# A change to a kernel

A Trainium2 kernel in raw Bass. Each change is traced through the code before it is run; then its result is given, and at the end why.

## The inputs

From the reference program:

~~~python
D_MODEL = 1024
BATCH = 1
SEQ = 256
DEPTH = 1
MLA_HEADS = 8
MLA_Q_RANK = 384
MLA_KV_RANK = 256
MLA_NOPE = 64
MLA_ROPE = 32
MLA_V = 64
MLA_SCALE = 1.0 / math.sqrt(MLA_NOPE + MLA_ROPE)
ROPE_THETA = 10000.0
FOX_HEADS = 8
FOX_DIM = 64
FOX_SCALE = 1.0 / math.sqrt(FOX_DIM)
D_FF = 2816
CONV_WIDTH = 3
BLOCK_Q = 128
EPS = 1e-6
N_ADA = 6
IN_SPLITS = (
    MLA_Q_RANK,
    MLA_KV_RANK,
    MLA_ROPE,
    FOX_HEADS * FOX_DIM,
    FOX_HEADS * FOX_DIM,
    FOX_HEADS * FOX_DIM,
    FOX_HEADS,
    D_MODEL,
    D_MODEL,
)
D_IN = sum(IN_SPLITS)
IN_OFFSETS = tuple(int(v) for v in np.cumsum(IN_SPLITS)[:-1])
D_MIX = D_MODEL
D_CONV = D_MIX // 2
D_ATTN = D_MIX - D_CONV
CONV_GROUPS = 8
HEAD_DIM = 64
V_DIM = 2 * HEAD_DIM
N_HEADS = D_ATTN // V_DIM
Q_WIDTH = N_HEADS * 2 * HEAD_DIM
D_IN_2 = 3 * D_CONV + 2 * Q_WIDTH + N_HEADS * V_DIM
Q_BLOCK = 128
N_EXPERT_GROUPS = 4
EXPERTS_PER_GROUP = 8
TOP_K = 2
D_EXPERT = D_MODEL // 2
_drawn_inputs = setup_inputs
def setup_inputs(seed=0):
    out = dict(first_inputs(seed))
    for name, value in second_inputs(seed + 1).items():
        if name != "x":
            out[name + "_2"] = value
    return out
def setup_inputs(seed=0):
    import zlib
    import numpy as np
    out = dict(_drawn_inputs(seed))
    spreads = {}
    factors = {'q_norm_g': 3.365,
     'kv_norm_g': 2.671,
     'conv_b': 3.641,
     'q_norm_g_2': 2.728,
     'k_norm_g_2': 3.502,
     'lambda_k2_2': 3.998,
     'conv_out_g_2': 11.115,
     'attn_subln_g_2': 12.358,
     'ffn_norm_g_2': 5.17}
    for name, (base, spread) in spreads.items():
        noise = np.random.default_rng([zlib.crc32(name.encode()), seed]).standard_normal(out[name].shape)
        drawn = base * np.exp(spread * noise) if base else spread * noise
        out[name] = __import__('jax').numpy.asarray(drawn.astype(out[name].dtype))
    for name, factor in factors.items():
        out[name] = (out[name] * factor).astype(out[name].dtype)
    return out
~~~

## The kernel

This version passes the check below. Parts that the changes do not touch are left out, as marked.

~~~python
import math
from contextlib import ExitStack
import numpy as np
import concourse.bass as bass
from concourse import mybir
F32 = mybir.dt.float32
F32R = mybir.dt.float32r
I32 = mybir.dt.int32
ALU = mybir.AluOpType
ACT = mybir.ActivationFunctionType
AX_X = mybir.AxisListType.X
P = 128
SEQ = 256
TT = SEQ // P
D = 1024
# ... lines 16 to 32 left out
GROUPS, EPG, D_EXP = 4, 8, 512
EXPERTS = GROUPS * EPG
CAP = 64
PER_IT = 4
UP_A = 6
TURNS = EXPERTS // PER_IT
LG = GROUPS + EXPERTS
PAIRS = EXPERTS // 2
UNIT = 8 * D_EXP
# ... lines 42 to 47 stand in the diff
CHUNKS = 4
ROW = {}
_at = 0
for _name, _n in (("b_ada", 48), ("mix_g", 8), ("q_g", 3), ("kv_g", 2), ("ffn_g", 8), ("fin_g", 8),
                  ("attn_g2", 8), ("conv_w2", 12), ("conv_out_g2", 4), ("subln", 1), ("ffn_g2", 8),
                  ("qg2", 1), ("kg2", 1), ("lam", 4)):
    ROW[_name] = _at
# ... lines 55 to 64 left out
def dense_items():
# ... lines 66 to 78 left out
        c0, n = win[nm]
# ... lines 80 to 123 left out
    n_chunk = n_ada = at = 0
    loaded, last = [0] * 8, {}
    for it in items:
        loaded[it["slot"]] += 16
        it["loaded"] = loaded[it["slot"]]
        it["before"] = last.get(it["slot"])
        last[it["slot"]] = it
# ... lines 131 to 135 left out
        it["at"] = at
        at += P * it["kn"] * it["n"]
    return items, n_chunk, loaded, at
# ... lines 139 to 146 left out
def build(nc, t, out):
    ctx = ExitStack()
    sems = {}
    def S(name):
        if name not in sems:
            sems[name] = ctx.enter_context(nc.semaphore(name))
        return sems[name]
    def sb(name, shape, dt=F32):
        return ctx.enter_context(nc.sbuf_tensor(name, shape, dt))
    with ctx:
        ps = ctx.enter_context(nc.psum_tensor("ps", [P, 8, 512], F32))
        ring = sb("ring", [P, RING1, SLOT])
        work = sb("work", [P, 2 * SLOT])
        with nc.sbuf_tensor("wl", [P, CHUNKS, CHUNK], F32R) as wl:
            pass
        slot6 = sb("slot6", [P, SLOT])
        with nc.sbuf_tensor("wh", [P, CHUNKS, CHUNK], F32R) as wh:
            pass
        slot3 = sb("slot3", [P, SLOT])
        with nc.sbuf_tensor("hL", [P, KD, SEQ], F32R) as hL, nc.sbuf_tensor("hH", [P, KD, SEQ], F32R) as hH:
            pass
        slot7 = sb("slot7", [P, 2 * KD * SEQ])
        with nc.sbuf_tensor("under_y0", [P, 8 * SEQ], F32), nc.sbuf_tensor("y_tok0", [P, D], F32) as y_tok0:
            pass
        aH = sb("aH", [P, 12, SEQ], F32R)
        with nc.sbuf_tensor("under_y1", [P, 8 * SEQ], F32), nc.sbuf_tensor("y_tok1", [P, D], F32) as y_tok1:
# ... lines 173 to 175 left out
        with nc.sbuf_tensor("eH", [P, D], F32R) as eH, nc.sbuf_tensor("eL", [P, D], F32R) as eL, \
                nc.sbuf_tensor("pick1", [P, TT, 2 * P], F32R) as pick1, nc.sbuf_tensor("pick0", [P, TT, 2 * P], F32R) as pick0:
# ... lines 178 to 180 left out
        with nc.sbuf_tensor("under_pickT", [P, 1536], F32), nc.sbuf_tensor("pickT", [P, SEQ], F32R) as pickT:
# ... lines 182 to 279 left out
        sel = rt(TT, GROUPS, EPG)
        comb = sb("comb", [P, TT, EXPERTS + PER_IT])
        posm = sb("posm", [P, TT, EXPERTS + PER_IT])
# ... lines 283 to 292 left out
        eactT = wc[:, 1024:1536].rearrange("p (k n) -> p k n", k=4)
        w_slot = sb("w_slot", [P, 1])
        y_tok = [y_tok0, y_tok1]
        W = {k: t[k] for k in t}
        items, n_chunk, base_loaded, _ = dense_items()
# ... lines 298 to 307 left out
            else:
                split(f"om{(i - 12) // 2}", i % 2, i % 2 + 1)
        def unit(u):
            i = u % UNITS
            if i < 2:
                return work[:, UNIT * i:UNIT * i + UNIT]
# ... lines 314 to 329 stand in the diff
        def _(sp):
            sp.dma_start(colT[:], W["cols"]).then_inc(S("cols_loaded"), 16)
            for it in items:
                before = it["before"]
                if before and before["chunks"]:
                    sp.wait_ge(S("chunk_low"), before["c1"])
                elif before:
                    sp.wait_ge(S("ada_used"), before["ada"])
                n = it["kn"] * it["n"]
# ... lines 339 to 345 stand in the diff
            sp.wait_ge(S("chunk_low"), IT["bg"]["c1"])
            load_unit(2)
            sp.wait_ge(S("chunk_used"), IT["bg"]["c1"])
            load_unit(3)
            sp.wait_ge(S("chunk_low"), IT["w2o_attn"]["c1"])
            load_unit(4)
            sp.wait_ge(S("att_logits"), 2 * HEADS + 2 * N_HEADS2)
            sp.wait_ge(S("mix_low"), N_HEADS2 + 4)
            load_unit(5)
            sp.wait_ge(S("chunk_low"), n_chunk)
            load_unit(6)
            sp.wait_ge(S("chunk_used"), n_chunk)
            load_unit(7)
            load_unit(8)
            def rest_of_pass(used):
                for u in range(UNITS, PER_PASS):
                    sp.wait_ge(S("unit_used"), used + (u - UNITS + 1))
                    load_unit(u)
            rest_of_pass(0)
            sp.wait_ge(S("npass_ready"), 1)
            n = sp.value_load(npass[0:1, 0:1], min_val=1, max_val=SEQ // CAP)
            with sp.If(n > 1):
                with sp.Fori(1, n) as p:
                    used = p * PER_PASS
                    sp.wait_ge(S("unit_used"), used)
# ... lines 371 to 381 stand in the diff
            def link(ins):
                chain[0] += 1
                ins.then_inc(S("pool_chain"), 1)
                pool.wait_ge(S("pool_chain"), chain[0])
            nc.gpsimd.memset(tri_ones[:, 0:2 * P], 1.0).then_inc(S("pool_chain"), 1)
            nc.gpsimd.memset(mask[:], 0.0).then_inc(S("pool_chain"), 1)
# ... lines 388 to 429 left out
        def _(act):
# ... lines 431 to 435 left out
            def split(name, a=0, b=None):
                it = IT[name]
                for ci in range(a, len(it["chunks"]) if b is None else b):
                    c = it["c0"] + ci
                    if ci == 0:
                        act.wait_ge(S(f"slot{it['slot']}_loaded"), it["loaded"])
# ... lines 442 to 444 left out
                    nc.scalar.activation(wh[:, c % CHUNKS, 0:n], src, ACT.Copy).then_inc(S("chunk_high"), 1)
            def done(name):
                act.wait_ge(S("chunk_used"), IT[name]["c1"])
            act.dma_start(xT[:].rearrange("p k n -> p (k n)"), W["x"]).then_inc(S("x_loaded"), 16)
# ... lines 449 to 457 left out
            def norm_high(n, shift, k0=0, k1=KD):
                for k in range(k0, k1):
                    act.wait_ge(S("norm_t"), IN_BASE[n] + k + 1)
                    if shift is None:
                        ins = nc.scalar.activation(hH[:, k, :], n_t[:, k, :], ACT.Copy)
# ... lines 463 to 484 left out
            for i in range(2):
                nc.scalar.activation(fqT[:, 2 * i:2 * i + 2, :].rearrange("p a b -> p (a b)"), ps[:, IT["fq"]["acc"] + i, :],
                                     ACT.Copy, scale=FOX_SCALE).then_inc(S("fq_out"), 1)
# ... lines 488 to 490 left out
            for i in range(2):
                nc.scalar.activation(fkT[:, 2 * i:2 * i + 2, :].rearrange("p a b -> p (a b)"), ps[:, IT["fk"]["acc"] + i, :],
                                     ACT.Copy).then_inc(S("fk_out"), 1)
# ... lines 494 to 496 left out
            for j in range(5):
                act.wait_ge(S("lat_turned"), j // 2 + 1)
                g = colT[:, ROW["q_g"] + j:ROW["q_g"] + j + 1]
                nc.scalar.activation(aH[:, j, :], ps[:, 4 + j // 2, 256 * (j % 2):256 * (j % 2) + 256], ACT.Copy, scale=g)\
# ... lines 501 to 507 left out
            def uq_out(i):
                for tt in range(TT):
                    nc.scalar.activation(q_tok[:, tt, 4 * i:4 * i + 4, :].rearrange("p h n -> p (h n)"),
                                         ps[:, IT[f"uq{i}"]["acc"] + tt, 0:384], ACT.Copy).then_inc(S("uq_out"), 1)
            def ukv_out(i):
                for tt in range(TT):
# ... lines 514 to 516 left out
                    nc.scalar.activation(v_tok[:, tt, 256 * i:256 * i + 256].rearrange("p (h n) -> p h n", h=4),
                                         kv[:, :, NOPE:NOPE + VDIM], ACT.Copy).then_inc(S("ukv_out"), 1)
# ... lines 519 to 528 left out
            def gate_out(j):
# ... lines 530 to 532 left out
                for i in range(2):
                    nc.scalar.activation(sig[:, 4 * j + 2 * i:4 * j + 2 * i + 2, :].rearrange("p a b -> p (a b)"),
                                         ps[:, IT[f"g{j}"]["acc"] + i, :], ACT.Copy).then_inc(S("gate_out"), 1)
            split("g1", 0, 2)
            gate_out(0)
            for i in range(4):
                act.wait_ge(S("k_turned"), i + 1)
                nc.scalar.activation(kT[0:QK, 2 * i:2 * i + 2, :].rearrange("p a b -> p (a b)"), ps[0:QK, 6 + i % 2, :],
                                     ACT.Copy).then_inc(S("kT_out"), 1)
# ... lines 542 to 547 left out
            def turn_out(a):
# ... lines 549 to 551 left out
                nc.scalar.activation(pT[:, a % 2, :], ps[:, 4, 0:3 * P], ACT.Copy).then_inc(S("att_pT"), 1)
            def o_high(j):
                act.wait_ge(S("att_pv"), 2 * j + 2)
                nc.scalar.activation(aH[:, (j + 4) % 8, :], ps[:, 5 + j % 2, 0:SEQ], ACT.Copy).then_inc(S("o_high"), 1)
# ... lines 556 to 578 left out
            for m in range(KD):
# ... lines 580 to 582 left out
                nc.scalar.activation(hH[:, m, :], yF[:, m, :], ACT.Copy).then_inc(S("y_high"), 1)
# ... lines 584 to 601 left out
            def ff_high(j):
# ... lines 603 to 606 left out
                nc.scalar.activation(aH[:, k:k + 2, :], actF[:, j % 2], ACT.Copy).then_inc(S("ff_high"), 1)
# ... lines 608 to 628 left out
            for k in range(KD):
                act.wait_ge(S("xT_ready"), XT_BASE[2] + k + 1)
                nc.scalar.activation(hH[:, k, :], xT[:, k, :], ACT.Copy, scale=scale_2[:, k:k + 1]).then_inc(S("norm_high"), 1)
# ... lines 632 to 636 left out
            nc.scalar.activation(r12_sq_b, ps[:, 5, 0:SEQ], ACT.Copy).then_inc(S("r12_out"), 1)
# ... lines 638 to 648 left out
            for tt in range(TT):
                nc.scalar.activation(v2[:, tt, :], ps[:, IT["v2"]["acc"] + tt, :], ACT.Copy, scale=r12[:, tt:tt + 1])\
# ... lines 651 to 655 left out
            for i in range(2):
                nc.scalar.activation(cz[:, 2 * i:2 * i + 2, :].rearrange("p a b -> p (a b)"), ps[:, IT["xc"]["acc"] + i, :],
                                     ACT.Copy).then_inc(S("xc_out"), 1)
            for i in range(2):
                act.wait_ge(S("k2_turned"), i + 1)
                nc.scalar.activation(kT2[:, 2 * i:2 * i + 2, :].rearrange("p a b -> p (a b)"), ps[:, 6 + i, :], ACT.Copy,
                                     scale=colT[:, ROW["kg2"]:ROW["kg2"] + 1]).then_inc(S("kT2_out"), 1)
            N2 = 2 * N_HEADS2
            def turn_out2(h):
# ... lines 665 to 669 left out
                nc.scalar.activation(pT[:, h % 2, :], ps[:, 4, 0:3 * P], ACT.Copy).then_inc(S("diff_pT"), 1)
# ... lines 671 to 678 left out
            def high_o2(h):
                act.wait_ge(S("o2_turned"), h + 1)
                nc.scalar.activation(aH[:, 4 + h, :], ps[:, 5, 256 * (h % 2):256 * (h % 2) + 256], ACT.Copy,
# ... lines 682 to 684 left out
            for st in range(N2):
# ... lines 686 to 688 left out
                elif 5 <= st < 7:
# ... lines 690 to 698 left out
                if st == 4:
                    act.wait_ge(S("cg_out"), 2)
                    for m in range(4):
                        nc.scalar.activation(cy[:, m, :], cz[:, m, :], ACT.Copy, scale=colT[:, w2c + 8 + m:w2c + 9 + m])\
# ... lines 703 to 711 left out
            for m in range(4):
                act.wait_ge(S("mixF"), m + 1)
                nc.scalar.activation(aH[:, m, :], cy[:, m, :], ACT.Copy).then_inc(S("mix_high"), 1)
# ... lines 715 to 719 left out
            for i in range(4):
                nc.scalar.activation(y_tok[i // 2][:, 512 * (i % 2):512 * (i % 2) + 512], ps[:, i, :], ACT.Copy)\
                    .then_inc(S("y_sum"), 1)
            act.wait_ge(S("norm_rstd"), 5)
            for i in range(4):
                hf, tt = divmod(i, 2)
                nc.scalar.activation(hnH[:, tt, 512 * hf:512 * hf + 512], ps[:, 2 * tt + hf, :], ACT.Copy,
# ... lines 727 to 731 left out
            def gather_out(turn, i):
                act.wait_ge(S("gathered"), turn * 4 + (i + 1))
                for kk in range(2):
                    g2 = ROW["ffn_g2"] + 2 * i + kk
                    ins = nc.scalar.activation(xg[:, 2 * i + kk, :], ps[:, 6 + i % 2, SEQ * kk:SEQ * kk + SEQ], ACT.Copy,
                                               scale=colT[:, g2:g2 + 1])
                ins.then_inc(S("xg_out"), 1)
            def weight_out(pair):
                act.wait_ge(S("pick_turned"), pair + 1)
                for j in range(2):
# ... lines 742 to 773 stand in the diff
                return nc.tensor.matmul(o_, l, r, start=start, stop=stop, skip_group_check=True)
            def chunk(name, ci, xh, xl, by_token, banks=None, first=True, last=True, ready=None):
                it = IT[name]
                n = it["n"]
                b0 = it["acc"] if banks is None else banks
                main = n if n > 520 else min(n, 512)
                k0, kn = it["chunks"][ci]
                c = it["c0"] + ci
                pe.wait_ge(S("chunk_low"), c + 1)
                for kk in range(kn):
# ... lines 784 to 786 left out
                    st, sp_ = first and k == 0, last and k == it["kn"] - 1
                    h = wh[:, c % CHUNKS, kk * n:(kk + 1) * n]
                    l = wl[:, c % CHUNKS, kk * n:(kk + 1) * n]
                    if by_token:
                        for tt in range(TT):
                            ts = slice(tt * P, tt * P + P)
# ... lines 793 to 801 left out
                    else:
                        for m in range(n // P):
                            cs = slice(m * P, m * P + P)
                            o_ = ps[:, b0 + m // 2, 256 * (m % 2):256 * (m % 2) + 256]
                            mm(o_, h[:, cs], xh[:, k, :], st and m % 2 == 0, False)
                            mm(o_, h[:, cs], xl[:, k, :], False, False)
                            ins = mm(o_, l[:, cs], xh[:, k, :], False, sp_)
                ins.then_inc(S("chunk_used"), 1)
            def linear(name, xh, xl, by_token, banks=None, first=True, last=True, ready=None):
                for ci in range(len(IT[name]["chunks"])):
                    chunk(name, ci, xh, xl, by_token, banks, first, last, ready)
            def ada_part(third, i):
                it = IT[f"ada{third}{i}"]
                pe.wait_ge(S(f"slot{it['slot']}_loaded"), it["loaded"])
# ... lines 816 to 827 left out
            def norm_totals(n, bank):
                rows_n = 2 if n == 2 else 1
                for k in range(KD):
                    pe.wait_ge(S("norm_sq"), SQ_BASE[n] + k + 1)
                    ins = mm(ps[0:rows_n, bank, 0:SEQ], gain_sq[:, k, :] if n == 2 else ones[:, 0:1], n_sq[:, k, :],
                             k == 0, k == KD - 1)
                ins.then_inc(S("norm_sum"), 1)
            def norm_columns(n, count, bank):
                rows_n = 2 if n == 2 else 1
                pe.wait_ge(S("norm_row"), count)
                for tt in range(TT):
                    c0 = SEQ + rows_n * tt
                    ins = nc.tensor.transpose(ps[:, bank, c0:c0 + rows_n], n_row[0:rows_n, tt * P:tt * P + P],
                                              ident[0:rows_n, 0:rows_n])
                ins.then_inc(S("norm_turned"), 1)
            def norm_sums(n, count, bank):
                norm_totals(n, bank)
                norm_columns(n, count, bank)
            def norm_spread(ready, count, src, bank, c0=0):
                pe.wait_ge(S(ready), count)
                for tt in range(TT):
                    ins = mm(ps[:, bank, c0 + tt * P:c0 + tt * P + P], src[:, tt:tt + 1].to_broadcast([P, P]), ident[:],
# ... lines 850 to 908 left out
            for i in range(4):
                for src, bank, sem, free in ((q_tok, 4, "q_turned", "qT_out"), (k_tok, 6, "k_turned", "kT_out")):
# ... lines 911 to 941 left out
            def turn(a):
# ... lines 943 to 1046 left out
            for src, bank, ready, sem in ((qn, 4, "qn", "q2_turned"), (kn, 6, "kn", "k2_turned")):
# ... lines 1048 to 1059 left out
            def scores2(a):
# ... lines 1061 to 1063 left out
                r = slice(64 * c, 64 * c + 64)
# ... lines 1065 to 1084 left out
            def values2(h):
# ... lines 1086 to 1088 left out
                vs = slice(h * V2, h * V2 + V2)
# ... lines 1090 to 1154 left out
            pe.wait_ge(S("sel"), 1)
            s0, s1 = (sel[:, tt].rearrange("p g e -> p (g e)") for tt in range(TT))
# ... lines 1157 to 1161 left out
            def gather(parity, i):
                pick = pick_in[parity]
                for kk in range(2):
                    k = 2 * i + kk
                    o_ = ps[:, 6 + i % 2, 256 * kk:256 * kk + 256]
                    for tt in range(TT):
                        mm(o_, hnH[:, tt, k * P:k * P + P], pick[:, tt, :], kk == 0 and tt == 0, False)
                        ins = mm(o_, hnL[:, tt, k * P:k * P + P], pick[:, tt, :], False, tt == TT - 1)
                ins.then_inc(S("gathered"), 1)
            def slots_of(parity, r, e0):
                pick = pick_in[parity].bitcast(F32)
                for tt in range(TT):
                    mm(ps[:, 5, 256:258], pick[:, tt, P * r:P * r + P], comb[:, tt, e0:e0 + 2], tt == 0, tt == TT - 1)
                for tt in range(TT):
                    ins = nc.tensor.transpose(ps[:, 5, P * tt:P * tt + P], pick[:, tt, P * r:P * r + P], ident[:])
                ins.then_inc(S("pick_turned"), 1)
            def gate_or_up(p, part, q):
                for half in range(2):
                    u = PER_PAIR * q + 2 * part + half
                    pe.wait_ge(*unit_loaded(u, p))
                    w = unit(u)
                    for kk in range(4):
                        k = 4 * half + kk
                        if part == 0 and q % 2 == 0 and k % 2 == 0:
                            pe.wait_ge(S("xg_out"), p * (4 * TURNS) + (2 * q + k // 2 + 1))
                        for j in range(2):
                            c0 = 64 * (2 * (q % 2) + j)
# ... lines 1189 to 1242 stand in the diff
                            for j in range(2):
# ... lines 1244 to 1263 stand in the diff
            V = nc.vector
            def link(ins):
                chain[0] += 1
                ins.then_inc(S("dve_chain"), 1)
                dve.wait_ge(S("dve_chain"), chain[0])
            def split(name, a=0, b=None):
                it = IT[name]
                for ci in range(a, len(it["chunks"]) if b is None else b):
# ... lines 1272 to 1274 left out
                    V.tensor_tensor(wl[:, c % CHUNKS, 0:n], src, wh[:, c % CHUNKS, 0:n].bitcast(F32), ALU.subtract)\
# ... lines 1276 to 1278 left out
            def mean_sq(dst, src, width, sem):
                V.tensor_scalar(dst, src, 1.0 / width, EPS, ALU.mult, ALU.add).then_inc(S(sem), 1)
            def norm_mean(n, count, bank):
                rows_n = 2 if n == 2 else 1
                dve.wait_ge(S("norm_sum"), count)
                V.tensor_copy(n_row[0:rows_n, :], ps[0:rows_n, bank, 0:SEQ]).then_inc(S("norm_row"), 1)
                dve.wait_ge(S("norm_turned"), count)
                cols = ps[:, bank, SEQ:SEQ + rows_n * TT].rearrange("p (t r) -> p r t", t=TT)
                mean_sq(ms[:, 0:TT], cols[:, 0, :], D, "norm_ms")
                return cols
            def norm_apply(n, bc, scale, shift):
                def low(k):
                    dve.wait_ge(S("norm_high"), IN_BASE[n] + k + 1)
                    if shift is None:
                        ins = V.tensor_tensor(hL[:, k, :], n_t[:, k, :], hH[:, k, :].bitcast(F32), ALU.subtract)
                    else:
                        ins = V.scalar_tensor_tensor(out=hL[:, k, :], in0=n_t[:, k, :], scalar=shift[:, k:k + 1],
                                                     in1=hH[:, k, :].bitcast(F32), op0=ALU.add, op1=ALU.subtract)
# ... lines 1297 to 1318 left out
            link(V.tensor_scalar(trig[:, 1], trig[:, 1], magic, None, ALU.add))
            link(V.tensor_scalar(trig[:, 1], trig[:, 1], magic, None, ALU.subtract))
            cur = trig[:, 0]
            for part in two_pi_parts():
                link(V.scalar_tensor_tensor(out=trig[:, 2], in0=trig[:, 1], scalar=-part, in1=cur, op0=ALU.mult, op1=ALU.add))
# ... lines 1324 to 1336 left out
            V.tensor_scalar(trig[:, 4], trig[:, 1], -2.0, 1.0, ALU.mult, ALU.add).then_inc(S("rope_steps"), 1)
# ... lines 1338 to 1341 left out
            def ada_out(third):
# ... lines 1343 to 1346 left out
                link(V.tensor_tensor(dst, src, b, ALU.add))
# ... lines 1348 to 1350 left out
            V.scalar_tensor_tensor(out=scale_m[:], in0=adaT[:, SC_M:SC_M + KD], scalar=1.0,
                                   in1=colT[:, ROW["mix_g"]:ROW["mix_g"] + KD], op0=ALU.add, op1=ALU.mult)\
# ... lines 1353 to 1367 left out
            link(V.tensor_scalar(ms[:, 0:2], ssq[:, 0:2], 1.0 / Q_RANK, EPS, ALU.mult, ALU.add))
# ... lines 1369 to 1380 left out
            link(V.tensor_tensor(fz[:, 0], ps[:, 4, 0:TT * HEADS].rearrange("p (t h) -> p t h", t=TT),
                                 bf_b.unsqueeze(1).to_broadcast([P, TT, HEADS]), ALU.add))
# ... lines 1383 to 1387 left out
            for j in range(5):
                dve.wait_ge(S("lat_high"), min(2 * (j // 2) + 2, 5))
                g = colT[:, ROW["q_g"] + j:ROW["q_g"] + j + 1]
                V.scalar_tensor_tensor(out=aL[:, j, :], in0=ps[:, 4 + j // 2, 256 * (j % 2):256 * (j % 2) + 256], scalar=g,
                                       in1=aH[:, j, :].bitcast(F32), op0=ALU.mult, op1=ALU.subtract).then_inc(S("lat_low"), 1)
            dve.wait_ge(S("logf_steps"), 2)
            V.tensor_tensor(fz[:, 2], fz[:, 0], fz[:, 1], ALU.subtract).then_inc(S("logf_steps"), 1)
# ... lines 1395 to 1467 left out
            def o_low(j):
                dve.wait_ge(S("o_high"), j + 1)
                V.tensor_tensor(aL[:, (j + 4) % 8, :], ps[:, 5 + j % 2, 0:SEQ], aH[:, (j + 4) % 8, :].bitcast(F32),
                                ALU.subtract).then_inc(S("o_low"), 1)
# ... lines 1472 to 1508 left out
            for i in range(2):
# ... lines 1510 to 1512 left out
                V.tensor_tensor(hL[:, 4 * i:4 * i + 4, :], yF[:, 4 * i:4 * i + 4, :], hH[:, 4 * i:4 * i + 4, :].bitcast(F32),
                                ALU.subtract).then_inc(S("y_low"), 1)
# ... lines 1515 to 1573 left out
            def low_2(k):
                dve.wait_ge(S("norm_high"), IN_BASE[3] + k + 1)
                V.scalar_tensor_tensor(out=hL[:, k, :], in0=xT[:, k, :], scalar=scale_2[:, k:k + 1],
                                       in1=hH[:, k, :].bitcast(F32), op0=ALU.mult, op1=ALU.subtract).then_inc(S("norm_in"), 1)
# ... lines 1578 to 1659 left out
            def diff_p(h):
# ... lines 1661 to 1667 left out
                for tt, (c0, n) in enumerate(((0, P), (P, 2 * P))):
                    v = prob_of(a0)[:, c0:c0 + n]
                    ins = V.scalar_tensor_tensor(out=v, in0=prob_of(a1)[:, c0:c0 + n], scalar=rinv[:, b1, tt:tt + 1], in1=v,
                                                 op0=ALU.mult, op1=ALU.add)
# ... lines 1672 to 1678 left out
            def taps(tap):
                for m in range(4):
# ... lines 1681 to 1683 left out
                    ins = V.scalar_tensor_tensor(out=v, in0=cz[:, m, 0:SEQ - tap], scalar=colT[:, col:col + 1], in1=v,
                                                 op0=ALU.mult, op1=ALU.add)
# ... lines 1686 to 1691 left out
            for st in range(N2):
# ... lines 1693 to 1710 left out
                elif 5 <= st < 7:
# ... lines 1712 to 1746 left out
            for m in range(4):
                dve.wait_ge(S("mix_high"), N_HEADS2 + m + 1)
                V.tensor_tensor(aL[:, m, :], cy[:, m, :], aH[:, m, :].bitcast(F32), ALU.subtract).then_inc(S("mix_low"), 1)
            split("w2o_conv", 2)
            done("w2o_conv")
            for m in range(KD):
                V.tensor_tensor(xT[:, m, :], ps[:, m // 2, 256 * (m % 2):256 * (m % 2) + 256], xT[:, m, :], ALU.add)\
# ... lines 1754 to 1756 left out
            link(V.tensor_tensor(ms[:, 0:TT], halves[:, :, 0], halves[:, :, 1], ALU.add))
            mean_sq(ms[:, 0:TT], ms[:, 0:TT], D, "norm_ms")
            def low_tokens(i):
                hf, tt = divmod(i, 2)
                cs = slice(512 * hf, 512 * hf + 512)
                dve.wait_ge(S("hn_high"), i + 1)
                dve.wait_ge(S("y_sum"), 2 * tt + hf + 1)
                V.scalar_tensor_tensor(out=hnL[:, tt, cs], in0=y_tok[tt][:, cs], scalar=rstd[:, tt:tt + 1],
                                       in1=hnH[:, tt, cs].bitcast(F32), op0=ALU.mult, op1=ALU.subtract).then_inc(S("hn_low"), 1)
# ... lines 1766 to 1782 left out
            link(V.tensor_reduce(lsel, gprod.rearrange("p t g e -> p t e g"), AX_X, ALU.add))
            first_max(lsel, m1, etmp, oh1, EPG)
            link(V.scalar_tensor_tensor(out=l2, in0=oh1, scalar=NEG, in1=lsel, op0=ALU.mult, op1=ALU.add))
            first_max(l2, m2, etmp, oh2, EPG)
            link(V.tensor_tensor(etmp, oh1, oh2, ALU.add))
            V.tensor_tensor(sel, etmp.unsqueeze(2).to_broadcast([P, TT, GROUPS, EPG]), gw, ALU.mult).then_inc(S("sel"), 1)
            V.tensor_tensor(ed, m2, m1, ALU.subtract).then_inc(S("e_shift"), 1)
            V.tensor_tensor(gtmp, gl, wide(gmax, GROUPS), ALU.subtract).then_inc(S("g_shift"), 1)
            for i in range(2):
                low_tokens(i)
            dve.wait_ge(S("places"), 1)
            for tt in range(TT):
                ins = V.tensor_tensor(posm[:, tt, 0:EXPERTS], ps[:, 7, 32 * tt:32 * tt + 32],
                                      sel[:, tt].rearrange("p g e -> p (g e)"), ALU.mult)
# ... lines 1797 to 1809 stand in the diff
            V.tensor_scalar(npass[0:1, 0:1], npass[0:1, 1:2], int(math.log2(CAP)), None, ALU.arith_shift_right)\
                .then_inc(S("npass_ready"), 1)
            dve.wait_ge(S("g_exp"), 1)
            link(V.tensor_reduce(gsum, gexp, AX_X, ALU.add))
            link(V.reciprocal(ggate, gsum))
            dve.wait_ge(S("e_exp"), 1)
            link(V.tensor_scalar(w1, ed, 1.0, None, ALU.add))
# ... lines 1817 to 1820 left out
            link(V.tensor_tensor(oh1, oh1, oh2, ALU.add))
            link(V.tensor_tensor(oh1, oh1, wide(ggate, EPG), ALU.mult))
            for tt in range(TT):
                ins = V.tensor_tensor(comb[:, tt, 0:EXPERTS].rearrange("p (g e) -> p g e", g=GROUPS),
                                      oh1[:, tt].unsqueeze(1).to_broadcast([P, GROUPS, EPG]),
                                      goh[:, tt].unsqueeze(2).to_broadcast([P, GROUPS, EPG]), ALU.mult)
            link(ins)
            V.tensor_copy(comb[:, :, EXPERTS:EXPERTS + PER_IT], comb[:, :, 0:PER_IT]).then_inc(S("sel"), 1)
            dve.wait_ge(S("y_sum"), 4)
# ... lines 1830 to 1845 stand in the diff
                    dve.wait_ge(S("e_silu"), pair + 1)
                    dve.wait_ge(S("unit_used"), pair * PER_PAIR + 4)
                    V.scalar_tensor_tensor(out=eact, in0=sg, scalar=w_slot[:, 0:1], in1=ps[:, 1, :], op0=ALU.mult, op1=ALU.mult)\
# ... lines 1849 to 1869 stand in the diff
    nc = bacc.Bacc("TRN2", target_bir_lowering=False, num_devices=1)
    given = {k: np.asarray(v) for k, v in inputs.items()}
    def flat(name):
        return given[name].reshape(given[name].shape[-2:])
    def by_row(a, width=P):
        return np.ascontiguousarray(a).reshape(-1, width)
    lam_rows = np.zeros((4, P), np.float32)
    for j, name in enumerate(("lambda_q1_2", "lambda_k1_2", "lambda_q2_2", "lambda_k2_2")):
        lam_rows[j, 0:HEAD2] = given[name].reshape(-1)
    rows = [by_row(given[name]) for name in ("b_ada", "norm_mix_g", "q_norm_g", "kv_norm_g", "norm_ffn_g", "norm_final_g",
                                             "attn_norm_g_2", "conv_w_2", "conv_out_g_2", "attn_subln_g_2", "ffn_norm_g_2")]
    rows += [by_row(np.tile(given[name].reshape(-1), 2)) for name in ("q_norm_g_2", "k_norm_g_2")]
    rows += [lam_rows, by_row(given["conv_w"]), by_row(given["conv_b"]), by_row(given["c"])]
    router = np.concatenate([flat("w_router_group_2"), flat("w_router_expert_2")], axis=1).reshape(KD, P, LG)
    cols = np.concatenate([np.concatenate(rows, axis=0).T, np.tile(given["b_forget"].reshape(1, HEADS), (P, 1)),
                           np.ascontiguousarray(given["positions"].reshape(TT, P).T.astype(np.int32)).view(np.float32),
                           router.transpose(1, 0, 2).reshape(P, KD * LG)], axis=1)
    items, _, _, total = dense_items()
    dense = np.empty(total, np.float32)
    for it in items:
        w = np.concatenate([flat(name)[P * k0:P * (k0 + it["kn"]), c0:c0 + n].reshape(it["kn"], P, n)
                            for name, k0, c0, n in it["srcs"]], axis=2)
        dense[it["at"]:it["at"] + w.size] = w.transpose(1, 0, 2).reshape(-1)
    feeds = {"cols": np.ascontiguousarray(cols), "dense": dense,
             "x": np.ascontiguousarray(flat("x").T.reshape(KD, P, SEQ).transpose(1, 0, 2).reshape(P, KD * SEQ))}
    experts = np.empty((PAIRS, PER_PAIR, P, 2, 4, D_EXP), np.float32)
    for i, name in enumerate(("w_exp_gate_2", "w_exp_up_2")):
# ... lines 1897 to 1902 stand in the diff
    build(nc, t, out)
    nc.finalize()
    res = run_bass_kernel_spmd(nc, [feeds], core_ids=[0])
    return res.results[0]["out"].reshape(1, SEQ, D)
~~~

## The check

Each version is built for the chip and then run in the instruction-level simulator with its race detector on. The run must end, and the outputs must be finite and agree with the reference within bounds. A version can fail by a data race, a semaphore race, a deadlock, NaN or inf, wrong values, a read of memory that it has not written, or a refusal by the build. The simulator fills memory that was never written with NaN and refuses most reads of bytes that still belong to an earlier tile.

## Change 1, to the kernel above

~~~diff
--- before.py
+++ after.py
@@ -42,6 +42,8 @@
 UNITS = 9
 PER_PAIR = 6
 PER_PASS = PER_PAIR * PAIRS
+Y_PASS = 4 * PAIRS + 2
+E_PASS = 2 * PAIRS + 1
 SLOT = 8 * 520
 RING1 = 3
 CHUNK = 2 * 520
@@ -314,16 +316,17 @@
             if i in (2, 4, 6):
                 return ring[:, IT[{2: "bg", 4: "w2o_attn", 6: "w2o_conv"}[i]]["slot"], 0:UNIT]
             return {3: slot7[:], 5: wb[:, 0:UNIT], 7: slot3[:, 0:UNIT], 8: slot6[:, 0:UNIT]}[i]
-        def unit_loaded(u, passes):
+        def unit_loaded(u, passes, quarter=0):
             i = u % UNITS
+            extra = 16 * quarter
             if i < 2:
                 name = f"slot{4 + i}_loaded"
             elif i in (2, 4, 6):
                 name = f"slot{IT[{2: 'bg', 4: 'w2o_attn', 6: 'w2o_conv'}[i]]['slot']}_loaded"
             else:
-                return S(f"unit{i}_loaded"), passes * (16 * unit_loads[i]) + 16 * (u // UNITS + 1)
-            return S(name), passes * (16 * unit_loads[i]) + (base_loaded[int(name[4])] + 16 * (u // UNITS + 1))
-        unit_loads = [len(range(i, PER_PASS, UNITS)) for i in range(UNITS)]
+                return S(f"unit{i}_loaded"), passes * (16 * unit_loads[i]) + 16 * (u // UNITS + 1) + extra
+            return S(name), passes * (16 * unit_loads[i]) + (base_loaded[int(name[4])] + 16 * (u // UNITS + 1)) + extra
+        unit_loads = [len(range(i, PER_PASS, UNITS)) + (i == (PER_PASS - 1) % UNITS) for i in range(UNITS)]
         out_v = out.rearrange("(t p) d -> p t d", p=P)
         block = ctx.enter_context(nc.Block())
         @block.sync
@@ -339,7 +342,12 @@
                 sp.dma_start(slot(it["slot"])[:, 0:n], W["dense"][it["at"]:it["at"] + P * n].rearrange("(p n) -> p n", p=P))\
                     .then_inc(S(f"slot{it['slot']}_loaded"), 16)
             def load_unit(u):
-                sp.dma_start(unit(u), W["experts"][u]).then_inc(unit_loaded(u, 0)[0], 16)
+                if u < PER_PASS - 1:
+                    sp.dma_start(unit(u), W["experts"][u]).then_inc(unit_loaded(u, 0)[0], 16)
+                else:
+                    for i in range(2):
+                        cs = slice(UNIT // 2 * i, UNIT // 2 * i + UNIT // 2)
+                        sp.dma_start(unit(u)[:, cs], W["experts"][u][:, cs]).then_inc(unit_loaded(u, 0)[0], 16)
             sp.wait_ge(S("k2_turned"), 2)
             load_unit(0)
             load_unit(1)
@@ -371,11 +379,11 @@
                     for u in range(UNITS):
                         load_unit(u)
                     rest_of_pass(used)
-            for i in range(4):
-                hf, tt = divmod(i, 2)
-                sp.wait_ge(S("y_sum"), n * (4 * PAIRS) + (i + 1))
-                sp.dma_start(out_v[:, tt, 512 * hf:512 * hf + 512], y_tok[tt][:, 512 * hf:512 * hf + 512]).then_inc(S("stored"), 16)
-            sp.wait_ge(S("stored"), 64)
+            for i in range(6):
+                tt, cs = i % 2, (slice(0, 512), slice(512, 768), slice(768, 1024))[i // 2]
+                sp.wait_ge(S("y_sum"), n * Y_PASS + (i - 1))
+                sp.dma_start(out_v[:, tt, cs], y_tok[tt][:, cs]).then_inc(S("stored"), 16)
+            sp.wait_ge(S("stored"), 96)
         @block.gpsimd
         def _(pool):
             chain = [0]
@@ -742,32 +750,37 @@
                     r = slice(64 * j, 64 * j + 64)
                     ins = nc.scalar.activation(w_slot[r, :], ps[r, 5, 256 + j:257 + j], ACT.Copy)
                 ins.then_inc(S("w_out"), 1)
-            for i in range(4):
-                gather_out(0, i)
             act.wait_ge(S("npass_ready"), 1)
             n = act.value_load(npass[0:1, 0:1], min_val=1, max_val=SEQ // CAP)
             with act.Fori(0, n) as p:
+                for i in range(4):
+                    gather_out(p * TURNS, i)
                 for q in range(PAIRS):
                     pair, next_turn = p * PAIRS + q, p * TURNS + (q // 2 + 1)
                     weight_out(pair)
                     act.wait_ge(S("unit_used"), pair * PER_PAIR + 2)
                     nc.scalar.activation(sg, ps[:, 0, :], ACT.Silu).then_inc(S("e_silu"), 1)
                     if q:
-                        act.wait_ge(S("e_put"), pair * 4)
+                        act.wait_ge(S("e_put"), p * Y_PASS + 4 * q)
                     nc.scalar.activation(pickT[:], ps[:, 5, 0:SEQ], ACT.Copy).then_inc(S("pickT_out"), 1)
                     act.wait_ge(S("e_turned"), pair + 1)
                     nc.scalar.activation(eactT.rearrange("p a b -> p (a b)"), ps[:, 2, :], ACT.Copy).then_inc(S("e_actT"), 1)
-                    if q % 2:
+                    if q % 2 and q < PAIRS - 1:
                         gather_out(next_turn, 0)
                         gather_out(next_turn, 1)
-                    for hf in range(2):
-                        act.wait_ge(S("unit_used"), pair * PER_PAIR + (5 + hf))
-                        nc.scalar.activation(eH[:, 512 * hf:512 * hf + 512], ps[:, 3 + hf, :], ACT.Copy).then_inc(S("e_high"), 1)
-                        if q == PAIRS - 1 and hf == 0:
+                    act.wait_ge(S("unit_used"), pair * PER_PAIR + 5)
+                    nc.scalar.activation(eH[:, 0:512], ps[:, 3, :], ACT.Copy).then_inc(S("e_high"), 1)
+                    if q < PAIRS - 1:
+                        if q % 2:
                             gather_out(next_turn, 2)
+                        act.wait_ge(S("unit_used"), pair * PER_PAIR + 6)
+                        nc.scalar.activation(eH[:, 512:1024], ps[:, 4, :], ACT.Copy).then_inc(S("e_high"), 1)
+                        if q % 2:
                             gather_out(next_turn, 3)
-                        elif q % 2 and q < PAIRS - 1:
-                            gather_out(next_turn, 2 + hf)
+                act.wait_ge(S("quarter_done"), p + 1)
+                nc.scalar.activation(eH[:, 512:768], ps[:, 4, 0:256], ACT.Copy).then_inc(S("e_high"), 1)
+                act.wait_ge(S("unit_used"), p * PER_PASS + PER_PASS)
+                nc.scalar.activation(eH[:, 768:1024], ps[:, 2, 0:256], ACT.Copy).then_inc(S("e_high"), 1)
         @block.tensor
         def _(pe):
             def mm(o_, l, r, start, stop):
@@ -1189,54 +1202,63 @@
                             ins = mm(ps[64 * j:64 * j + 64, part, :], xg[:, k, c0:c0 + 64],
                                      w[:, 2048 * j + 512 * kk:2048 * j + 512 * kk + 512], k == 0, k == KD - 1)
                     ins.then_inc(S("unit_used"), 1)
-            def put(i, bank):
-                hf, tt = divmod(i, 2)
-                cs = slice(512 * hf, 512 * hf + 512)
-                mm(ps[:, bank, :], pickT[:, P * tt:P * tt + P], eH[:, cs], True, False)
-                mm(ps[:, bank, :], pickT[:, P * tt:P * tt + P], eL[:, cs], False, True).then_inc(S("e_put"), 1)
-            pe.wait_ge(S("pick_half"), 2)
-            for i in range(4):
-                if i >= 2:
-                    pe.wait_ge(S("xg_out"), i - 1)
-                if i % 2 == 0:
-                    pe.wait_ge(S("hn_low"), i + 2)
-                gather(0, i)
-            pe.wait_ge(S("sel"), 2)
-            slots_of(0, 0, 0)
+            def put(tt, c0, n, bank):
+                mm(ps[:, bank, 0:n], pickT[:, P * tt:P * tt + P], eH[:, c0:c0 + n], True, False)
+                mm(ps[:, bank, 0:n], pickT[:, P * tt:P * tt + P], eL[:, c0:c0 + n], False, True).then_inc(S("e_put"), 1)
             pe.wait_ge(S("npass_ready"), 1)
             n = pe.value_load(npass[0:1, 0:1], min_val=1, max_val=SEQ // CAP)
             with pe.Fori(0, n) as p:
+                pe.wait_ge(S("pick_half"), p * (2 * TURNS) + 2)
+                for i in range(4):
+                    if i >= 2:
+                        pe.wait_ge(S("xg_out"), p * (4 * TURNS) + (i - 1))
+                    if i % 2 == 0:
+                        pe.wait_ge(S("hn_low"), i + 2)
+                    gather(0, i)
+                pe.wait_ge(S("sel"), 2)
+                slots_of(0, 0, 0)
                 for q in range(PAIRS):
                     pair = p * PAIRS + q
                     turn, parity = p * TURNS + (q // 2 + 1), (q // 2 + 1) % 2
+                    y_sum = p * Y_PASS + 4 * q
+                    filled = q % 2 and q < PAIRS - 1
                     gate_or_up(p, 0, q)
                     gate_or_up(p, 1, q)
+                    def put_last(half):
+                        for i in (range(0, 2), range(2, 4))[half]:
+                            hf, tt = divmod(i, 2)
+                            put(tt, 512 * hf, 512, (3, 4, 6, 7)[i])
                     if q:
-                        pe.wait_ge(S("e_low"), pair * 2)
+                        pe.wait_ge(S("e_low"), p * E_PASS + 2 * q)
                         pe.wait_ge(S("pickT_out"), pair)
                         if q >= 2:
-                            pe.wait_ge(S("y_sum"), pair * 4)
-                        for i in range(4):
-                            put(i, (3, 4, 6, 7)[i])
+                            pe.wait_ge(S("y_sum"), y_sum)
+                        put_last(0)
+                        if filled:
+                            put_last(1)
                     pe.wait_ge(S("e_act"), pair + 1)
                     for f in range(4):
                         ins = nc.tensor.transpose(ps[:, 2, f * P:f * P + P], eact[:, f * P:f * P + P], ident[:])
                     ins.then_inc(S("e_turned"), 1)
+                    if q and not filled:
+                        put_last(1)
                     pe.wait_ge(S("pickT_out"), pair + 1)
-                    if q % 2:
+                    if q % 2 == 0:
+                        slots_of((q // 2) % 2, 1, 2 * q + 2)
+                    elif filled:
                         pe.wait_ge(S("pick_half"), turn * 2 + 2)
                         slots_of(parity, 0, 2 * q + 2)
                         for i in range(2):
-                            pe.wait_ge(S("y_sum"), pair * 4 + (i + 3))
+                            pe.wait_ge(S("y_sum"), y_sum + (i + 3))
                             gather(parity, i)
-                    else:
-                        slots_of((q // 2) % 2, 1, 2 * q + 2)
                     for hf in range(2):
                         u = PER_PAIR * q + 4 + hf
                         if hf == 0:
                             pe.wait_ge(S("e_actT"), pair + 1)
                         if q:
-                            pe.wait_ge(S("y_sum"), pair * 4 + (hf + 1))
+                            pe.wait_ge(S("y_sum"), y_sum + (hf + 1))
+                        if u == PER_PASS - 1:
+                            break
                         pe.wait_ge(*unit_loaded(u, p))
                         w = unit(u)
                         for k in range(4):
@@ -1244,20 +1266,28 @@
                                 ins = mm(ps[64 * j:64 * j + 64, 3 + hf, :], eactT[:, k, 64 * j:64 * j + 64],
                                          w[:, 2048 * j + 512 * k:2048 * j + 512 * k + 512], k == 0, k == 3)
                         ins.then_inc(S("unit_used"), 1)
-                        if q == PAIRS - 1 and hf == 0:
-                            for i in range(2, 4):
-                                pe.wait_ge(S("xg_out"), turn * 4 + (i - 1))
-                                gather(parity, i)
-                            pe.wait_ge(S("e_low"), pair * 2 + 1)
-                            for i in range(2):
-                                put(i, i)
-                        elif q % 2 and q < PAIRS - 1:
+                        if filled:
                             pe.wait_ge(S("xg_out"), turn * 4 + (hf + 1))
                             gather(parity, 2 + hf)
-                pe.wait_ge(S("e_low"), (p + 1) * (2 * PAIRS))
-                for i in range(2, 4):
-                    put(i, 1 + i)
-                pe.wait_ge(S("y_sum"), p * (4 * PAIRS) + (4 * PAIRS + 4))
+                for quarter in range(2):
+                    pe.wait_ge(*unit_loaded(PER_PASS - 1, p, quarter))
+                    w = unit(PER_PASS - 1)[:, 2048 * quarter:2048 * quarter + 2048]
+                    for k in range(4):
+                        for j in range(2):
+                            ins = mm(ps[64 * j:64 * j + 64, 4 - 2 * quarter, 0:256], eactT[:, k, 64 * j:64 * j + 64],
+                                     w[:, 1024 * j + 256 * k:1024 * j + 256 * k + 256], k == 0, k == 3)
+                    ins.then_inc(S("unit_used" if quarter else "quarter_done"), 1)
+                    if quarter == 0:
+                        pe.wait_ge(S("e_low"), p * E_PASS + (2 * PAIRS - 1))
+                        pe.wait_ge(S("pickT_out"), p * PAIRS + PAIRS)
+                        for tt in range(TT):
+                            put(tt, 0, 512, tt)
+                pe.wait_ge(S("y_sum"), p * Y_PASS + (4 * PAIRS))
+                for quarter in range(2):
+                    pe.wait_ge(S("e_low"), p * E_PASS + (2 * PAIRS + quarter))
+                    for tt in range(TT):
+                        put(tt, 512 + 256 * quarter, 256, (6, 7, 3, 5)[2 * quarter + tt])
+                pe.wait_ge(S("y_sum"), p * Y_PASS + (Y_PASS + 4))
         @block.vector
         def _(dve):
             chain = [0]
@@ -1797,13 +1827,13 @@
             link(ins)
             V.tensor_scalar(posm[:, :, EXPERTS:EXPERTS + PER_IT], posm[:, :, 0:PER_IT], float(CAP), None, ALU.subtract)
             link(V.tensor_reduce(npass_f[0:1, 0:1], ps[0:1, 7, 64:96], AX_X, ALU.max))
-            def pick_tokens(e0, turn, parity):
+            def pick_tokens(e0, parity):
                 for tt in range(TT):
                     V.tensor_tensor(pick_in[parity][:, tt, :].rearrange("p (e s) -> p e s", e=PER_IT),
                                     slot_no[:].unsqueeze(1).to_broadcast([P, PER_IT, CAP]),
                                     posm[:, tt, e0:e0 + PER_IT].unsqueeze(2).to_broadcast([P, PER_IT, CAP]), ALU.is_equal)\
                         .then_inc(S("pick_half"), 1)
-            pick_tokens(0, 0, 0)
+            pick_tokens(0, 0)
             for i in range(2, 4):
                 low_tokens(i)
             link(V.tensor_scalar(npass[0:1, 1:2], npass_f[0:1, 0:1], float(CAP - 1), None, ALU.add))
@@ -1830,16 +1860,15 @@
             dve.wait_ge(S("npass_ready"), 1)
             n = dve.value_load(npass[0:1, 0:1], min_val=1, max_val=SEQ // CAP)
             with dve.Fori(0, n) as p:
-                def add_put(pair, i, bank):
-                    hf, tt = divmod(i, 2)
-                    v = y_tok[tt][:, 512 * hf:512 * hf + 512]
-                    dve.wait_ge(S("e_put"), pair * 4 + (i + 1))
-                    dve.wait_ge(S("y_sum"), pair * 4 + (i + 1))
-                    V.tensor_tensor(v, v, ps[:, bank, :], ALU.add).then_inc(S("y_sum"), 1)
-                def low_out(pair, hf):
-                    dve.wait_ge(S("e_high"), pair * 2 + (hf + 1))
-                    cs = slice(512 * hf, 512 * hf + 512)
-                    V.tensor_tensor(eL[:, cs], ps[:, 3 + hf, :], eH[:, cs].bitcast(F32), ALU.subtract).then_inc(S("e_low"), 1)
+                def add_put(at, tt, c0, n, bank):
+                    v = y_tok[tt][:, c0:c0 + n]
+                    dve.wait_ge(S("e_put"), p * Y_PASS + (at + 1))
+                    dve.wait_ge(S("y_sum"), p * Y_PASS + (at + 1))
+                    V.tensor_tensor(v, v, ps[:, bank, 0:n], ALU.add).then_inc(S("y_sum"), 1)
+                def low_out(at, c0, n, bank):
+                    dve.wait_ge(S("e_high"), p * E_PASS + (at + 1))
+                    cs = slice(c0, c0 + n)
+                    V.tensor_tensor(eL[:, cs], ps[:, bank, 0:n], eH[:, cs].bitcast(F32), ALU.subtract).then_inc(S("e_low"), 1)
                 for q in range(PAIRS):
                     pair = p * PAIRS + q
                     dve.wait_ge(S("w_out"), pair + 1)
@@ -1849,21 +1878,25 @@
                         .then_inc(S("e_act"), 1)
                     if q:
                         for i in range(4):
-                            add_put(pair - 1, i, (3, 4, 6, 7)[i])
-                    if q % 2 == 0:
-                        turn = p * TURNS + q // 2 + 1
+                            hf, tt = divmod(i, 2)
+                            add_put(4 * q - 4 + i, tt, 512 * hf, 512, (3, 4, 6, 7)[i])
+                    if q % 2 == 0 and q < PAIRS - 2:
+                        turn = q // 2 + 1
                         dve.wait_ge(S("pick_turned"), pair + 1)
-                        pick_tokens((q // 2 + 1) * PER_IT, turn, (q // 2 + 1) % 2)
-                    low_out(pair, 0)
+                        pick_tokens(turn * PER_IT, turn % 2)
+                    low_out(2 * q, 0, 512, 3)
                     if q < PAIRS - 1:
-                        low_out(pair, 1)
-                for i in range(2):
-                    add_put((p + 1) * PAIRS - 1, i, i)
-                low_out((p + 1) * PAIRS - 1, 1)
-                for i in range(2, 4):
-                    add_put((p + 1) * PAIRS - 1, i, 1 + i)
+                        low_out(2 * q + 1, 512, 512, 4)
+                low_out(2 * PAIRS - 1, 512, 256, 4)
+                for tt in range(TT):
+                    add_put(4 * PAIRS - 4 + tt, tt, 0, 512, tt)
+                low_out(2 * PAIRS, 768, 256, 2)
+                for i in range(4):
+                    quarter, tt = divmod(i, 2)
+                    add_put(4 * PAIRS - 2 + i, tt, 512 + 256 * quarter, 256, (6, 7, 3, 5)[i])
                 V.tensor_scalar(slot_no[:], slot_no[:], float(CAP), None, ALU.add).then_inc(S("slot_next"), 1)
                 dve.wait_ge(S("slot_next"), p + 1)
+                pick_tokens(0, 0)
 def kernel(**inputs):
     import concourse.bacc as bacc
     from concourse.bass_utils import run_bass_kernel_spmd
@@ -1897,6 +1930,8 @@
         w = given[name].reshape(PAIRS, 2, 2, 4, P, D_EXP)
         experts[:, 2 * i:2 * i + 2] = w.transpose(0, 2, 4, 1, 3, 5)
     experts[:, 4:6] = given["w_exp_down_2"].reshape(PAIRS, 2, 4, P, 2, D_EXP).transpose(0, 4, 3, 1, 2, 5)
+    last = given["w_exp_down_2"].reshape(PAIRS, 2, 4, P, 2, 2, D_EXP // 2)[-1, :, :, :, 1]
+    experts[-1, -1] = last.transpose(2, 3, 0, 1, 4).reshape(P, 2, 4, D_EXP)
     feeds["experts"] = experts.reshape(PER_PASS, P, UNIT)
     t = {name: nc.dram_tensor(name, a.shape, mybir.dt.from_np(a.dtype), kind="ExternalInput").ap() for name, a in feeds.items()}
     out = nc.dram_tensor("out", (SEQ, D), F32, kind="ExternalOutput").ap()
~~~

### Trace

1. Hunks in order.
   - Constants: `Y_PASS = 4*16+2 = 66`, `E_PASS = 33`.
   - `unit_loaded` gains `quarter`; `unit_loads` gains 1 for slot (95 % 9) = 5.
   - `load_unit(95)` becomes two half DMAs, each +16 on `unit5_loaded`.
   - The store becomes six DMAs with new `y_sum` counts; `stored` 96.
   - ACT: first gathers move into the pass loop; `e_put` counts change; the last pair's eH is cut at 512/768.
   - PE: first gathers and `slots_of(0,0,0)` move into the loop; `put(tt,c0,n,bank)`; `put_last` is split round the transposes; the tail has quarters in banks 4 and 2.
   - DVE: `add_put`, `low_out` rewritten; `pick_tokens(0,0)` at the end of a pass; the last turn's pick is dropped.
   - Host: the last unit's layout is reordered.

2. Host layout. `w_exp_down_2` as (16,2,4,128,2,2,256), `[-1,:,:,:,1]` gives (j,k,P,quarter,256). Transpose (2,3,0,1,4) gives (P,quarter,j,k,256). The offset is 2048*quarter + 1024*j + 256*k. PE reads `w[:, 1024*j+256*k ...]` inside the quarter's 2048 columns. They agree. The size P*4096 matches `(P,2,4,D_EXP)`.

3. Load counts. Unit 95 has i = 5, u//9 = 10; slot 5 holds units 5,14,...,95, which is 11 units, and `unit_loads[5] = 12`. First half: 16*11 = 176; second: 192. Next pass, unit 5: 192+16 = 208. Correct. Can 176 be met by the second half's increments while the first is in flight? The two half DMAs share `unit5_loaded`, and both are issued back to back with no wait between. The DMA page says two DMAs in flight on one semaphore let the later one's early completions fill the count, so a wait at 176 can pass before the first half has landed. Earlier loads are separated: unit 86's load precedes a `unit_used` wait that follows its consumption. For unit 95, `sp.wait_ge(unit_used, used + 87)`, then DMA A and DMA B on `unit5_loaded`, both unordered. PE waits `unit_loaded(95,p,0)` = 176, then reads columns 0:2048, written by A. Question: does an existing stream do the same? `stored` gets several, but is waited on only at its total. Slots loaded in base: each load waits for the prior item's use, so one in flight per slot. The half pair is therefore the first place with an intermediate wait on two flying DMAs. This is a wait that different increments can meet.

4. Is there a line that orders A before B? `for i in range(2): ... sp.dma_start(...).then_inc(unit_loaded(u, 0)[0], 16)` has no wait between. Both are issued from SP, on one queue; the Trainium skill's DMA page says completion is not FIFO per issuing engine, with a +1 from each of the engines. Each half is [128, 2048], k = 16 on the same engines, and each engine's semaphore write is strongly ordered after its own earlier writes. So engine 0 may add for A and B before engine 15 adds for A: 8 engines done with both gives 16. The wait at 176 then passes early. No line closes this.

5. PE `y_sum`. Initial 4 come from ACT. At q the wait `y_sum` = 4q: initial 4 plus adds 4(q-1) = 4q. Correct. After q = 15: 4*15+4 = 64 expected; `y_sum >= p*66 + 64` before the quarter puts is met after q = 15's adds of pair 14: 4+60 = 64. Tail adds 6: total 70 = 66+4, matching the last wait. The store waits `n*66 + (i-1)`: total for n passes is 66n+4. The last pass's tail adds are at base 66(n-1)+64+1 = 66n-1 for at=60. Store 0 (tt 0, 0:512) needs 66n-1; store 5 needs 66n+4. Both agree.

6. `e_put`/`e_low`. Pair 15 gives `put(tt,0,512,tt)` into banks 0,1 as e_put 61, 62, then four more to 66. `add_put(60+tt)` waits 61, 62; `add_put(62+i)` 63..66. ACT waits `p*66+4q` before overwriting pickT, so at q = 15, 60 puts; correct. `e_low`: q = 15 hf 0 gives 31, and PE waits 31 for eL[:,0:512]; quarters wait 32, 33. DVE: low_out at 31 waits e_high 32, which ACT raises after `quarter_done`. All match. `e_high` counts 2 per pair for 15, then 3: 33.

7. Banks in the tail. Quarter 0 writes bank 4 columns 0:256; bank 4 held put 1 of pair 14, read by add i = 1 at y_sum 4q+2, waited by `y_sum + (hf+1)` at hf = 1 before the break. Quarter 1 writes bank 2, read by ACT's eactT copy, which `e_actT` closes at hf 0. Puts to banks 0,1: bank 0 read by sg's Silu, bank 1 by DVE's eact; `e_act` closes both. Banks 6,7: the adds at 63, 64 precede the 64 wait. Bank 3: read by low_out(30), closed by e_low 31. Bank 5: pickT copy, closed by `pickT_out`. DVE reads bank 4 in low_out(31) while quarter 1 writes bank 2: different banks.

8. eH for pair 15 0:512: the earlier readers, pair 14 puts, are done before y_sum waits that PE makes ahead of `unit_used` 95. eH[:,512:768] waits quarter_done, later than the puts. pickT at q = 15 waits 60 puts; correct.

9. Deadlock trial. At q = 15, `filled` is false; put_last(1) follows the transposes, and bank 6, 7 use needs xg copies: `xg_out` waits in `gate_or_up` at q = 14 k up to 8 cover 2*14+4 = 32. Closes. At q odd, filled: put_last whole before gathers; same as earlier. At even q, put_last(1) runs before slots_of; DVE's `add_put` precedes pick. No cycle.

10. Pass turn. PE in pass p waits `pick_half >= p*16 + 2`. Per pass picks: turns 1..7 (14) plus the end's 2 = 16. Matches. `turn*2+2` with turn = p*8+q//2+1 agrees. hnL waits persist. xg_out p*32+(i-1) fits 32 per pass.

11. Weighing. Counts, banks and layouts agree. The one open point is the pair of DMAs into `unit5_loaded` with a wait at the intermediate 176, which holds for every run's code regardless of data. A checker of semaphores would see a wait that increments of either DMA can satisfy. The forecast is a semaphore race at that wait, ahead of any data race it implies.

Verdict before the run: it fails with a semaphore race (chance of passing: 14 in 100).

### Result

The version failed with a semaphore race.

~~~text
SemaphoreRace: PE (I-8610) waits for semaphore $113 unit5_loaded >= 176, which can be met by SP (I-350) (incremented it to 176) and also by SP (I-351) (incremented it to 192): on hardware the wait may pass after either.
~~~

## Trying a fix

Step 3 already found this fault, and step 4 the missing order: the two half loads I-350 and I-351 share `unit5_loaded` ($113), so PE's wait at 176 in I-8610 is not tied to the first half. Each half needs its own semaphore, with `unit_loads[5]` back at 11.

~~~diff
--- before.py
+++ after.py
@@ -319,5 +319,6 @@
         def unit_loaded(u, passes, quarter=0):
             i = u % UNITS
-            extra = 16 * quarter
+            if quarter:
+                return S("last_half_loaded"), passes * 16 + 16
             if i < 2:
                 name = f"slot{4 + i}_loaded"
@@ -325,7 +326,7 @@
                 name = f"slot{IT[{2: 'bg', 4: 'w2o_attn', 6: 'w2o_conv'}[i]]['slot']}_loaded"
             else:
-                return S(f"unit{i}_loaded"), passes * (16 * unit_loads[i]) + 16 * (u // UNITS + 1) + extra
-            return S(name), passes * (16 * unit_loads[i]) + (base_loaded[int(name[4])] + 16 * (u // UNITS + 1)) + extra
-        unit_loads = [len(range(i, PER_PASS, UNITS)) + (i == (PER_PASS - 1) % UNITS) for i in range(UNITS)]
+                return S(f"unit{i}_loaded"), passes * (16 * unit_loads[i]) + 16 * (u // UNITS + 1)
+            return S(name), passes * (16 * unit_loads[i]) + (base_loaded[int(name[4])] + 16 * (u // UNITS + 1))
+        unit_loads = [len(range(i, PER_PASS, UNITS)) for i in range(UNITS)]
         out_v = out.rearrange("(t p) d -> p t d", p=P)
         block = ctx.enter_context(nc.Block())
@@ -348,5 +349,5 @@
                     for i in range(2):
                         cs = slice(UNIT // 2 * i, UNIT // 2 * i + UNIT // 2)
-                        sp.dma_start(unit(u)[:, cs], W["experts"][u][:, cs]).then_inc(unit_loaded(u, 0)[0], 16)
+                        sp.dma_start(unit(u)[:, cs], W["experts"][u][:, cs]).then_inc(unit_loaded(u, 0, i)[0], 16)
             sp.wait_ge(S("k2_turned"), 2)
             load_unit(0)
~~~

The first half alone raises `unit5_loaded` to 176 and the second alone raises `last_half_loaded` to 16 per pass. The next load on either semaphore follows a `unit_used` wait that comes after PE read unit 95. In a second pass unit 5 waits for 176 + 16 = 192, as its loads give. One more semaphore is taken. The main risk is a fault in the reordered tail that the first message hid; its printed bank and `y_sum` counts close. Chance of passing: 83 in 100.

The patched version ran through, but was refused by a rule of the check.

~~~text
negative_wait: it waits on a semaphore against a negative constant, or a register that may be negative, for which a chip waits for ever: leave such a wait out: ['SP_tmp_736']
~~~

### A second try, on top of the first

The first fault is gone: the version ran through, so the two half loads no longer meet in one wait. What now shows is a fault that it hid, a rule of the check on wait values. The message names only the register `SP_tmp_736`. On SP, `sp.wait_ge(S("y_sum"), n * Y_PASS + (i - 1))` adds -1 for i = 0; it is the only printed SP wait with a negative term, though its value is 65 at n = 1. Change 1 brought the term in: the old line added i + 1. A repair has to keep the wait without a negative term. After n passes the tail adds at 60 and 61 bring `y_sum` to 66n - 1 and 66n, so 66n serves store 0 as well as store 1.

~~~diff
--- before.py
+++ after.py
@@ -383,5 +383,5 @@
             for i in range(6):
                 tt, cs = i % 2, (slice(0, 512), slice(512, 768), slice(768, 1024))[i // 2]
-                sp.wait_ge(S("y_sum"), n * Y_PASS + (i - 1))
+                sp.wait_ge(S("y_sum"), n * Y_PASS + max(i - 1, 0))
                 sp.dma_start(out_v[:, tt, cs], y_tok[tt][:, cs]).then_inc(S("stored"), 16)
             sp.wait_ge(S("stored"), 96)
~~~

Stores 0 and 1 both wait for 66n and the other four for 66n + 1 to 66n + 4, so every store still follows its add, and the last count is the 66n + 4 that the adds reach. No later add waits for a store, so the one later wait adds no cycle. The remaining risk is that `SP_tmp_736` belongs to another expression, or that the rule cannot bound the product either; the loop's `used`, a product too, was not named. Chance of passing: 90 in 100.

The patched version passed the check.

The pass confirms both patches together; the patched version was not run on a chip. The race is cured. The second patch adds a little more order than needed: store 0 now waits for 66n, so for the add at 61 too, though its own add at 60 ends at 66n - 1. The refused count was never below 65, so that patch removes no wait that would have hung on a chip: it only meets the rule of the check. The early start on the first half of unit 95 stays.

## Why change 1 failed

The deciding rule is on the Trainium skill's DMA page: with two DMAs in flight on one semaphore, early engine completions of the second can fill the count of the first. The increments of the second half are ordered neither after PE's wait nor after the increments that it counts, so they race with it. The page reports stale partitions on trn2 from this pattern in one test program, so a chip could read stale weights. The kernel before the change loaded unit 95 with one DMA, so no wait fell between two totals in flight.

The second fault is one of form. By the check's message, a wait against a register that may be negative is refused, since a chip waits for ever on a negative value. The message names only a register; that it belongs to this wait is borne out by the pass after this line alone was changed. The term `(i - 1)` is -1 at i = 0, though the sum is at least 65 for n from 1 up. The old `(i + 1)` was always positive.

The trace in hindsight. Steps 3 and 4 decided the first fault, with the right cause and the example of eight engines finishing both halves.

Step 5 has the right totals, and its 66n - 1 for store 0 is exact. It checked that the count is reached, but not the form of the wait, where `(i - 1)` goes negative. The second fault was missed there, and so step 11's "The one open point" is false: this wait was open too.

Step 8 is false in "are done before y_sum waits that PE makes ahead of `unit_used` 95": in the first pass those waits at q = 15 are 60 and 61, and of pair 14's four adds they cover the first alone. ACT's own `e_put` wait for 60, ahead of the pickT copy, covers all of pair 14's puts.

Step 9's "k up to 8" is wrong: k ends at 7 and the last wait is at k = 6, though its total of 32 stands. Its "same as earlier" is an appeal, not a check.

The patched version passed, so the check found no fault in the banks, counts and order of steps 6 to 10. That bears out their conclusions, not each reason given.

To carry over. When one load is split into several DMAs so that a consumer can start on the first part, check that no wait falls between the totals of two DMAs in flight on one semaphore: an intermediate count does not say which of them has landed. When a wait's count is rewritten, check also that its value cannot go negative at any index. Where a register is in it, write it so that the check can see this: here a -1 added to a register product was refused although the sum was positive.
